# A change to a kernel

A Trainium2 kernel in raw Bass. Each change is traced through the code before it is run; then its result is given, and at the end why.

## The inputs

From the reference program:

~~~python
D_MODEL = 2048
BATCH = 1
SEQ = 512
DEPTH = 1
DEC_BATCH = 8
DEC_SEQ = 8
PAST_LEN = 1024
PAGE_SIZE = 128
HEAD_DIM = 128
POOL_WINDOWS = (2, 4, 8, 16)
POOL_GROUPS = len(POOL_WINDOWS)
POOL_GROUP_WIDTH = D_MODEL // 16
POOL_WIDTH = POOL_GROUPS * POOL_GROUP_WIDTH
POOL_STATE = max(POOL_WINDOWS) - 1
FOX_HEADS = D_MODEL // 256
FOX_WIDTH = FOX_HEADS * HEAD_DIM
MEM_HEADS = 4
MEM_WIDTH = MEM_HEADS * HEAD_DIM
N_MEM = 256
N_BRANCH = 3
IN_COLS = POOL_WIDTH + 3 * FOX_WIDTH + FOX_HEADS + MEM_WIDTH + N_BRANCH * D_MODEL
Q_BLOCK = 128
FORGET_BIAS = 3.0
PEER_HEADS = 8
PEER_N_KEYS = 128
PEER_N_EXPERTS = PEER_N_KEYS * PEER_N_KEYS
PEER_KEY_DIM = 256
PEER_HALF = PEER_KEY_DIM // 2
PEER_TOPK = 16
PEER_BLOCK = 128
RMS_EPS = 1e-6
kernel_name = "pool_fox_mem_peer_hybrid_step"
F32 = jnp.float32
~~~

The reference program's inputs, by name, type and shape:

~~~text
x_prompt: float32 [1, 512, 2048]
x_sample: float32 [8, 8, 2048]
cache_k: float32 [1, 80, 128, 8, 128]
cache_v: float32 [1, 80, 128, 8, 128]
cache_logf: float32 [1, 80, 128, 8]
state_pool: float32 [1, 8, 15, 512]
cache_mem_k: float32 [1, 8, 256, 4, 128]
cache_mem_v: float32 [1, 8, 256, 4, 128]
page_table: int32 [8, 8]
mem_prompt: float32 [1, 256, 2048]
norm_mix_g: float32 [1, 2048]
w_in: float32 [1, 2048, 10248]
b_f: float32 [1, 8]
pool_w: float32 [1, 4, 128, 128]
pool_scale: float32 [1, 512]
mem_norm_g: float32 [1, 2048]
w_mem_k: float32 [1, 2048, 512]
w_mem_v: float32 [1, 2048, 512]
w_up_pool: float32 [1, 512, 2048]
w_up_fox: float32 [1, 1024, 2048]
w_up_mem: float32 [1, 512, 2048]
w_out: float32 [1, 2048, 2048]
norm_ffn_g: float32 [1, 2048]
w_peer_q: float32 [1, 2048, 2048]
peer_subkeys: float32 [1, 8, 2, 128, 128]
peer_u: float32 [1, 16384, 2048]
peer_v: float32 [1, 16384, 2048]
norm_final_g: float32 [2048]
~~~

## The kernel

This version passes the check below. Parts that the changes do not touch are left out, as marked.

~~~python
import numpy as np
from contextlib import ExitStack
import concourse.bass as bass
from concourse import mybir
F32, F32R, I32, U32 = mybir.dt.float32, mybir.dt.float32r, mybir.dt.int32, mybir.dt.uint32
ACT, ALU, AX = mybir.ActivationFunctionType, mybir.AluOpType, mybir.AxisListType
D = 2048
P = 128
KC = D // P
T_P, T_S = 512, 64
T = T_P + T_S
HALF = T // 2
NBLK = 5
ROWS = [128, 128, 128, 128, 64]
DB, DT = 8, 8
FOX, MEM, HD = 8, 4, 128
N_MEM = 256
PAGES, PAGE = 8, 128
# ... lines 19 to 21 left out
SCALE = float(HD) ** -0.5
EPS = 1e-6
# ... lines 24 to 29 stand in the diff
BASE = 16512
O_IDENT, O_SMALL, O_MKT, O_MVTOK, O_GB, O_ATT, O_Z, O_R1 = 0, 512, 1536, 5632, 9728, 17920, 27168, 103200
# ... lines 32 to 38 stand in the diff
    def sem(name):
        live.append(nc.alloc_semaphore(name=name))
        return live[-1]
    def recycle():
        nc.clear_and_free_semaphores(live)
        live.clear()
# ... lines 45 to 50 stand in the diff
        ss, ms, rstd = small[:, 8:13], small[:, 16:21], small[:, 24:29]
        ss_m, ms_m, rstd_m = small[:, 32:34], small[:, 36:38], small[:, 40:42]
        ss2, ms2, rstd2 = small[:, 44:49], small[:, 50:55], small[:, 56:61]
        mk_t = at("mk_t", [P, MEM, N_MEM], F32, O_MKT)
        mv_tok = at("mv_tok", [P, 2, MEM * HD], F32, O_MVTOK)
        g_row = at("g_row", [P, D], F32, O_GB)
        raw = at("w_raw", [P, 4, 1024], F32, O_W)
        w_hi = at("w_hi", [P, 2, 1024], F32R, O_W + 16384)
        w_lo = at("w_lo", [P, 2, 1024], F32R, O_W + 24576)
        acc = ctx.enter_context(nc.psum_tensor("acc", [P, 2, 2, 512], F32))
        tps = ctx.enter_context(nc.psum_tensor("tps", [P, 4, 512], F32))
        def stream_sems(tag):
            return dict(loaded=[sem(f"{tag}_w_loaded{k}") for k in range(4)], hi=sem(f"{tag}_hi_ready"),
                        lo=sem(f"{tag}_lo_ready"), mm=sem(f"{tag}_half_done"),
                        act=sem(f"{tag}_act_drained"), dve=sem(f"{tag}_dve_drained"))
        def load_stripes(sp, w, n, q):
# ... lines 67 to 76 left out
        def split_hi(act, i, s, q):
            for h in range(2):
                j = 2 * s + h
                act.wait_ge(q["loaded"][j % 4], 16 * (i + j // 4 + 1))
                act.wait_ge(q["mm"], 4 * i + j + 1)
                nc.scalar.activation(w_hi[:, h, :], raw[:, j % 4, :], ACT.Copy).then_inc(q["hi"], 1)
        def split_lo(dve, i, s, q):
            for h in range(2):
# ... lines 85 to 87 left out
                nc.vector.tensor_tensor(w_lo[:, h, :], raw[:, j % 4, :], w_hi[:, h, :].bitcast(F32),
                                        ALU.subtract).then_inc(q["lo"], 1)
        def lagged(eng, n, split, drain):
            split(0, 0)
            pairs = (n - 1) // 2
# ... lines 93 to 97 left out
            if n % 2 == 0:
                split(pairs, 1)
                drain(pairs, 0)
# ... lines 101 to 109 stand in the diff
                        dst, first, last_c = out(cc, b, cn) if out else (acc[:, par, b, 0:cn], 0, KC - 1)
                        last = nc.tensor.matmul(dst, l_, r_[:, cc, c0:c0 + cn],
                                                start=(cc == first and p_ == 0),
# ... lines 113 to 137 stand in the diff
            s_tp, s_hi, s_lo = (sem(f"{tag}_{x}") for x in ("transposed", "hi_out", "lo_out"))
            s_x = [sem(f"{tag}_x_loaded{k}") for k in range(2)] if load else None
            with nc.Block() as block:
                @block.sync
                def _(sp):
                    sp.dma_start(g_row[:], g_in.rearrange("(o d) -> o d", o=1).to_broadcast([P, D])).then_inc(s_g, 16)
                    if tag == "mem":
                        for dst, name in ((ident[:], "ident"), (pool_scale, "pool_scale"), (b_f, "b_f")):
                            sp.dma_start(dst, a[name]).then_inc(s_g, 16)
# ... lines 147 to 152 left out
                def _(act):
                    def squares(b):
# ... lines 155 to 220 left out
            def _(sp):
                load_stripes(sp, a["w_mem"], 2 * MEM, q)
                sp.wait_ge(q["act"], 2 + 2 * MEM)
                sp.dma_start(a["mem_out"], mkv_t[:]).then_inc(s_mout, 16)
                sp.wait_ge(s_mout, 16)
# ... lines 226 to 229 left out
            def _(act):
                lagged(act, 2 * MEM, lambda i, s: split_hi(act, i, s, q), lambda i, s: drain_mem(act, i, s))
                act.wait_ge(q["act"], 2 + MEM)
                nc.scalar.activation(mk_t[:], mkv_t[:, 0:MEM, :], ACT.Copy)
# ... lines 234 to 250 left out
        x_hi = at("x_hi", [P, KC, T], F32R, O_R1)
        x_lo = at("x_lo", [P, KC, T], F32R, O_R2)
# ... lines 253 to 268 left out
            def _(sp):
                load_stripes(sp, a["w_z"], NZ, q1)
            @block.scalar
            def _(act):
                lagged(act, NZ, lambda i, s: split_hi(act, i, s, q1), lambda i, s: act_z(act, i, s))
            @block.vector
            def _(dve):
                lagged(dve, NZ, lambda i, s: split_lo(dve, i, s, q1), lambda i, s: dve_z(dve, i, s))
            @block.tensor
            def _(pe):
                multiply_stripes(pe, NZ, x_hi, x_lo, HALVES, q1)
        gate_out = at("gate_out", [P, 2, T], F32, O_GB)
        q2 = stream_sems("gate")
# ... lines 282 to 284 left out
            def _(sp):
                load_stripes(sp, a["w_gate"], NGATE, q2)
# ... lines 287 to 304 left out
            def _(act):
                lagged(act, NGATE, lambda i, s: split_hi(act, i, s, q2), lambda i, s: drain_gate(act, i, s))
            @block.vector
            def _(dve):
                with dve.Fori(0, NGATE // 2) as i:
                    split_lo(dve, i, 0, q2)
                    split_lo(dve, i, 1, q2)
            @block.tensor
            def _(pe):
                multiply_stripes(pe, NGATE, x_hi, x_lo, HALVES, q2, use=("act",))
# ... lines 315 to 343 left out
        s_un, s_st, s_pd, s_ym, s_yo = (sem(f"pool_{x}") for x in ("chain", "state_loaded", "pooled", "mixed", "drained"))
# ... lines 345 to 394 left out
                def link(ins):
                    chain[0] += 1
                    ins.then_inc(s_un, 1)
                    dve.wait_ge(s_un, chain[0])
# ... lines 399 to 735 left out
        bt_hi = at("bt_hi", [P, KC, T], F32R, O_Z)
        bt_lo = at("bt_lo", [P, KC, T], F32R, O_Z + KC * T * 4)
        m_hi = at("m_hi", [P, KC, T], F32R, O_R1)
        m_lo = at("m_lo", [P, KC, T], F32R, O_R2)
# ... lines 740 to 745 left out
            def _(act):
                for g in range(4):
                    nc.scalar.activation(bt_hi[:, 4 * g:4 * g + 4, :], b_t[:, 4 * g:4 * g + 4, :], ACT.Copy).then_inc(s_bh, 1)
            @block.vector
            def _(dve):
                for g in range(4):
                    dve.wait_ge(s_bh, g + 1)
                    nc.vector.tensor_tensor(bt_lo[:, 4 * g:4 * g + 4, :], b_t[:, 4 * g:4 * g + 4, :],
                                            bt_hi[:, 4 * g:4 * g + 4, :].bitcast(F32), ALU.subtract)
        q3 = stream_sems("merge")
        s_gl = [sem(f"gates_loaded{k}") for k in range(2)]
        s_m0, s_m1, s_m2 = sem("pool_branch_taken"), sem("fox_branch_taken"), sem("mem_branch_taken")
        s_mch, s_mrd, s_mh, s_ml = sem("merge_chain"), sem("merged_ready"), sem("merged_hi"), sem("merged_lo")
        with nc.Block() as block:
            @block.sync
            def _(sp):
                load_stripes(sp, a["w_up"], KC, q3)
            @block.gpsimd
            def _(pool):
                for s in range(KC):
                    if s >= 2:
                        pool.wait_ge(s_m2, s)
                    pool.dma_start(g_in[:, s % 2, :, :], gates_dram[3 * s:3 * s + 3, :, :].rearrange("g p t -> p g t")).then_inc(s_gl[s % 2], 16)
            @block.scalar
            def _(act):
                def drain(i, s):
                    act.wait_ge(s_mrd, 2 * i + s + 1)
                    nc.scalar.activation(m_hi[:, bass.ds(2 * i + s, 1), :], merged[:].rearrange("p (o t) -> p o t", o=1), ACT.Copy).then_inc(s_mh, 1)
                lagged(act, KC, lambda i, s: split_hi(act, i, s, q3), drain)
            @block.vector
            def _(dve):
# ... lines 777 to 795 left out
                lagged(dve, KC, lambda i, s: split_lo(dve, i, s, q3), drain)
            @block.tensor
            def _(pe):
                pe.sem_inc(q3["mm"], 2)
                pe.sem_inc(s_m0, 2)
                pe.sem_inc(s_m1, 1)
                pe.sem_inc(s_m2, 1)
                pe.sem_inc(s_ml, 1)
                def one(i, s):
                    par = s % 2
                    def out(cc, b, cn):
                        if cc < 4:
                            return acc[:, par, b, 0:cn], 0, 3
# ... lines 809 to 822 stand in the diff
        recycle()
        O_X1 = O_ATT
        O_T = O_X1 + NBLK * D * 4
        x1 = at("x1", [P, NBLK, D], F32, O_X1)
        mo = at("mo", [P, 2, T], F32, O_T)
        q4 = stream_sems("out")
        s_xl, s_ot, s_oa = sem("x_reloaded"), sem("out_transposed"), sem("out_added")
        with nc.Block() as block:
            @block.sync
            def _(sp):
                load_stripes(sp, a["w_out"], KC, q4)
            @block.gpsimd
            def _(pool):
                pool.dma_start(x1[:, 0:4, :], a["x"][0:T_P, :].rearrange("(b p) d -> p b d", p=P)).then_inc(s_xl, 16)
                pool.dma_start(x1[0:T_S, 4, :], a["x"][T_P:T, :]).then_inc(s_xl, 16)
            @block.scalar
            def _(act):
                def drain(i, s):
                    act.wait_ge(q4["mm"], 4 * i + 2 * s + 4)
                    act.wait_ge(s_ot, 2 * i + s + 1)
                    nc.scalar.activation(mo[:, s % 2, :].rearrange("p (b t) -> p b t", b=2), acc[:, s % 2, :, 0:HALF], ACT.Copy).then_inc(q4["act"], 1)
                lagged(act, KC, lambda i, s: split_hi(act, i, s, q4), drain)
            @block.vector
            def _(dve):
                def drain(i, s):
                    n, par = 2 * i + s, s % 2
                    dve.wait_ge(s_ot, n + 3)
                    dst = x1[:, 0:4, bass.ds(n * P, P)]
                    nc.vector.tensor_tensor(dst, tps[:, 2 * par, :].rearrange("p (b t) -> p b t", b=4), dst, ALU.add)
                    dst = x1[0:T_S, 4, bass.ds(n * P, P)]
                    nc.vector.tensor_tensor(dst, tps[0:T_S, 2 * par + 1, 0:P], dst, ALU.add).then_inc(s_oa, 1)
                dve.wait_ge(s_xl, 32)
# ... lines 855 to 861 stand in the diff
                    for b in range(NBLK):
                        dst = tps[:, 2 * par, b * P:(b + 1) * P] if b < 4 else tps[0:T_S, 2 * par + 1, 0:P]
                        last = nc.tensor.transpose(dst, mo[:, par, b * P:b * P + ROWS[b]], ident[:])
# ... lines 865 to 871 stand in the diff
        hn = at("hn", [P, 2, D], F32, O_T)
        norm_transposed("ffn", NBLK, ROWS, a["norm_ffn_g"], lambda b: x1[0:ROWS[b], b, :], None, h_hi, h_lo, (ss2, ms2, rstd2), hn)
        qp = at("qp", [P, 2 * PH, T], F32, O_T)
        q5 = stream_sems("peerq")
# ... lines 876 to 878 left out
            def _(sp):
                load_stripes(sp, a["w_pq"], 2 * PH, q5)
            @block.scalar
            def _(act):
                lagged(act, 2 * PH, lambda i, s: split_hi(act, i, s, q5), lambda i, s: act_q(act, i, s))
            @block.vector
            def _(dve):
                lagged(dve, 2 * PH, lambda i, s: split_lo(dve, i, s, q5), lambda i, s: dve_q(dve, i, s))
            @block.tensor
            def _(pe):
                multiply_stripes(pe, 2 * PH, h_hi, h_lo, HALVES, q5)
        recycle()
        place = [O_T + 2 * PH * T * 4]
        def then(name, shape, dtype):
            size = int(np.prod(shape[1:])) * 4
# ... lines 894 to 929 stand in the diff
                        n = 4 * b + g
                        bank = acc[:, n % 4 // 2, n % 2, :]
# ... lines 932 to 938 left out
            def _(act):
                for b in range(NBLK + 1):
                    if b < NBLK:
                        if b >= 2:
                            act.wait_ge(s_dd, b - 1)
                        for g in range(4):
# ... lines 945 to 947 left out
                            nc.scalar.activation(sc[0:r, b % 2, 4 * g:4 * g + 4, :],
                                                 acc[0:r, n % 4 // 2, n % 2, :].rearrange("p (k c) -> p k c", k=4), ACT.Copy).then_inc(s_qkc, 1)
                    if b >= 1:
                        r = ROWS[b - 1]
                        act.wait_ge(s_tk, LINKS * (b - 1) + 10)
                        nc.scalar.activation(ebest[0:r], ebest[0:r], ACT.Exp).then_inc(s_ex, 1)
            @block.vector
            def _(dve):
                def topk(b, par, r):
                    count = [0]
                    def link(ins):
                        count[0] += 1
                        ins.then_inc(s_tk, 1)
                        dve.wait_ge(s_tk, LINKS * b + count[0])
# ... lines 962 to 967 stand in the diff
                            link(nc.vector.tensor_tensor(
                                cand[0:r].rearrange("p h (x y) -> p h x y", x=PTOP),
# ... lines 970 to 990 left out
                    for side in range(2):
                        link(nc.vector.tensor_tensor(onehot[0:r], sel_f[0:r, side, :].unsqueeze(2).to_broadcast([r, NEXP, PTOP]),
                                                     iota[0:r].unsqueeze(1).to_broadcast([r, NEXP, PTOP]), ALU.is_equal))
                        oh4 = onehot[0:r].rearrange("p (h k) x -> p h k x", h=PH)
# ... lines 995 to 1121 stand in the diff
    negsel_s = np.zeros((DB, FOX, DB, FOX, DT), np.float32)
    for h in range(FOX):
# ... lines 1124 to 1131 left out
    cnt = np.array([[1.0 / min(t + 1, w) for t in range(16)] for w in WINDOWS], np.float32)
    return {
# ... lines 1134 to 1139 stand in the diff
    import concourse.bacc as bacc
    from concourse.bass_utils import run_bass_kernel_spmd
# ... lines 1142 to 1144 left out
    cols = {}
    o = 0
    for name, n in (("u", pw), ("q", fw), ("k", fw), ("v", fw), ("f", FOX), ("qm", mw), ("g", 3 * D)):
        cols[name] = w_in[:, o:o + n]
# ... lines 1149 to 1151 left out
    arrays = {
# ... lines 1153 to 1165 left out
        "pool_w": np.ascontiguousarray(g["pool_w"][0].transpose(1, 0, 2)),
        "pool_scale": np.ascontiguousarray(g["pool_scale"][0].reshape(4, P).T),
# ... lines 1168 to 1173 stand in the diff
    }
    nc = bacc.Bacc("TRN2", target_bir_lowering=False, num_devices=1)
# ... lines 1176 to 1198 left out
~~~

## The check

Each version is built for the chip and then run in the instruction-level simulator with its race detector on. The run must end, and the outputs must be finite and agree with the reference within bounds. A version can fail by a data race, a semaphore race, a deadlock, NaN or inf, wrong values, a read of memory that it has not written, or a refusal by the build. The simulator fills memory that was never written with NaN and refuses most reads of bytes that still belong to an earlier tile. The race detector takes semaphore waits and drains, with what follows from them, as order. Queue order serves between TensorE's matmuls and transposes, except in the row-tile case below; on another engine it does not order a compute instruction's write after an earlier compute instruction's read, whatever the distance. It also counts as data races, when nothing orders them, two engines on one PSUM bank and 32-partition quadrant, reads included; two matmuls from different row tiles of one tiling mode into one bank and quadrant; and two Pool instructions in which different Q7 cores both read or both write the same 16 partitions, the cores being counted from each operand's start partition. A wait on an engine's compute instruction covers its earlier compute instructions. Most reads of SBUF or PSUM bytes last written under another tensor's name are refused, padding included.

## Change 1, to the kernel above

~~~diff
--- before.py
+++ after.py
@@ -24,6 +24,10 @@
 NEG = -1e30
 PH, PK, PTOP, NKEY = 8, 16, 16, 128
 NEXP = PH * PTOP
+N_EXPERTS = NKEY * NKEY
+NTILE = N_EXPERTS // P
+ND = T - P
+GRP = 8
 Q0, QM0, K0, V0, U0, F0, NZ = 0, 8, 12, 20, 28, 32, 33
 NGATE = 3 * KC
 RING = 6
@@ -32,7 +36,6 @@
 O_R2, O_W = O_R1 + KC * T * 4, O_R1 + 2 * KC * T * 4
 def build(nc, a):
     ctx = ExitStack()
-    names = {}
     def at(name, shape, dtype, offset):
         return nc.alloc_sbuf_tensor_at(name, shape, dtype, offset=BASE + offset)
     live = []
@@ -45,6 +48,8 @@
         nc.all_engine_barrier()
     with ctx:
         gates_dram = nc.dram_tensor("gates_scratch", [NGATE, P, T], F32, kind="Internal").ap()
+        acts_dram = nc.dram_tensor("activations_scratch", [NTILE, P, ND], F32, kind="Internal").ap()
+        route_dram = nc.dram_tensor("routes_scratch", [N_EXPERTS * ND, 1], F32, kind="Internal").ap()
         ident = at("ident", [P, P], F32, O_IDENT)
         small = at("small", [P, 64], F32, O_SMALL)
         b_f, pool_scale = small[0:FOX, 0:1], small[:, 4:8]
@@ -101,9 +106,11 @@
                 drain(pairs, 1)
             else:
                 drain(pairs, 0)
-        def multiply_half(pe, j, par, h, x_hi, x_lo, cols, q, out=None):
+        def multiply_half(pe, par, h, x_hi, x_lo, cols, q, out=None, before=None):
             for c in range(8):
                 cc = 8 * h + c
+                if before:
+                    before(cc)
                 wh, wl = w_hi[:, h, c * P:(c + 1) * P], w_lo[:, h, c * P:(c + 1) * P]
                 for (p_, l_, r_) in ((0, wh, x_hi), (1, wh, x_lo), (2, wl, x_hi)):
                     for b, (c0, cn) in enumerate(cols):
@@ -113,25 +120,28 @@
                                                 stop=(cc == last_c and p_ == 2))
             last.then_inc(q["mm"], 1)
         HALVES = [(0, HALF), (HALF, HALF)]
-        def multiply_stripes(pe, n, x_hi, x_lo, cols, q, use=("act", "dve"), after=None):
-            def one(i, s):
+        def multiply_stripes(pe, n, x_hi, x_lo, cols, q, use=("act", "dve"), between=None):
+            def one(i, s, mid=True):
                 for h in range(2):
                     pe.wait_ge(q["lo"], 4 * i + 2 * s + h + 1)
                     if h == 0:
                         for u in use:
                             pe.wait_ge(q[u], 2 * i + s + 1)
-                    multiply_half(pe, None, s % 2, h, x_hi, x_lo, cols, q)
+                    elif between and mid:
+                        between(i, s - 1)
+                    multiply_half(pe, s % 2, h, x_hi, x_lo, cols, q)
             pe.sem_inc(q["mm"], 2)
             for u in use:
                 pe.sem_inc(q[u], 2)
-            if after is None:
-                with pe.Fori(0, n // 2) as i:
-                    one(i, 0)
-                    one(i, 1)
-                if n % 2:
-                    one(n // 2, 0)
-            else:
-                lagged(pe, n, one, after)
+            one(0, 0, mid=False)
+            pairs = (n - 1) // 2
+            with pe.Fori(0, pairs) as i:
+                one(i, 1)
+                one(i, 2)
+            if n % 2 == 0:
+                one(pairs, 1)
+            if between:
+                between(pairs, (n - 1) % 2)
         def norm_transposed(tag, n_blk, rows, g_in, x_of, load, x_hi, x_lo, stat, xn):
             ss_, ms_, r_ = stat
             s_g, s_sq, s_ms, s_rt, s_r, s_xn = (sem(f"{tag}_{x}") for x in ("g_loaded", "squared", "mean", "root", "rstd", "normed"))
@@ -809,14 +819,12 @@
                         if cc < 12:
                             return tps[:, b, 0:cn], 4, 11
                         return tps[:, 2 + b, 0:cn], 12, KC - 1
+                    def before(cc):
+                        if cc in (0, 4, 12):
+                            pe.wait_ge({0: s_m0, 4: s_m1, 12: s_m2}[cc], 2 * i + s + 1)
                     for h in range(2):
                         pe.wait_ge(q3["lo"], 4 * i + 2 * s + h + 1)
-                        if h == 0:
-                            pe.wait_ge(s_m0, 2 * i + s + 1)
-                            pe.wait_ge(s_m1, 2 * i + s + 1)
-                        else:
-                            pe.wait_ge(s_m2, 2 * i + s + 1)
-                        multiply_half(pe, None, par, h, bt_hi, bt_lo, HALVES, q3, out=out)
+                        multiply_half(pe, par, h, bt_hi, bt_lo, HALVES, q3, out=out, before=before)
                 with pe.Fori(0, KC // 2) as i:
                     one(i, 0)
                     one(i, 1)
@@ -855,7 +863,7 @@
                 lagged(dve, KC, lambda i, s: split_lo(dve, i, s, q4), drain)
             @block.tensor
             def _(pe):
-                def after(i, s):
+                def between(i, s):
                     n, par = 2 * i + s, s % 2
                     pe.wait_ge(q4["act"], n + 3)
                     pe.wait_ge(s_oa, n + 1)
@@ -865,7 +873,7 @@
                     last.then_inc(s_ot, 1)
                 pe.sem_inc(s_ot, 2)
                 pe.sem_inc(s_oa, 2)
-                multiply_stripes(pe, KC, m_hi, m_lo, HALVES, q4, use=("act",), after=after)
+                multiply_stripes(pe, KC, m_hi, m_lo, HALVES, q4, use=("act",), between=between)
         recycle()
         h_hi = at("h_hi", [P, KC, T], F32R, O_R1)
         h_lo = at("h_lo", [P, KC, T], F32R, O_R2)
@@ -894,36 +902,52 @@
             t_ = at(name, shape, dtype, place[0])
             place[0] += (size + 31) // 32 * 32
             return t_
-        eidx = at("eidx", [P, NBLK, NEXP], I32, O_MKT)
-        gate = at("gate", [P, NBLK, NEXP], F32, O_MKT + NBLK * NEXP * 4)
-        sk = then("sk", [P, 2 * PH, NKEY], F32)
-        sc = then("sc", [P, 2, 2 * PH, NKEY], F32)
-        sc_b = then("sc_b", [P, 2 * PH, NKEY], F32)
+        eidx = at("eidx", [P, NEXP, NBLK], I32, O_MKT)
+        route = at("route", [P, NEXP, NBLK], I32, O_MKT + NBLK * NEXP * 4)
+        gate = at("gate", [P, NEXP, NBLK], F32, O_MKT + 2 * NBLK * NEXP * 4)
+        onehot = at("onehot", [P, NEXP, PTOP], F32, O_GB)
+        sc = at("sc", [P, 2, 2 * PH, NKEY], F32, O_W)
+        sc_b = at("sc_b", [P, 2 * PH, NKEY], F32, O_W + 16384)
+        cand2 = at("cand", [P, 2, PH, PTOP * PTOP], F32, O_W)
+        cand_b = at("cand_b", [P, PH, PTOP * PTOP], F32, O_W + 16384)
+        sk = at("sk", [P, 2 * PH, NKEY], F32, O_W + 24576)
+        part = at("part", [P, 2, NEXP], F32, O_W + 32768)
+        zero = at("zero", [P, 512], F32, O_W + 32768 + 1024)
         top = then("top", [P, 2 * PH, PTOP], F32)
         tidx = then("tidx", [P, 2 * PH, PTOP], U32)
         tidx_f = then("tidx_f", [P, 2 * PH, PTOP], F32)
-        cand = then("cand", [P, PH, PTOP * PTOP], F32)
-        cand_b = then("cand_b", [P, PH, PTOP * PTOP], F32)
         best = then("best", [P, PH, PTOP], F32)
         sel = then("sel", [P, PH, PTOP], U32)
         sel_a = then("sel_a", [P, 2, NEXP], U32)
         sel_f = then("sel_f", [P, 2, NEXP], F32)
-        onehot = then("onehot", [P, NEXP, PTOP], F32)
-        part = then("part", [P, 2, NEXP], F32)
         iota = then("iota16", [P, PTOP], F32)
+        tok = then("token", [P, 8], F32)
         ebest = then("ebest", [P, PH, PTOP], F32)
         esum = then("esum", [P, 2, PH], F32)
+        assert place[0] <= O_R1
         s_skl, s_qk, s_qkc, s_dd, s_tk, s_ex = (sem(f"topk_{x}") for x in ("keys_loaded", "scores", "copied", "block_done", "chain", "exps"))
         s_tick = sem("topk_tick")
-        LINKS = 21
+        s_z0, s_z1 = sem("zero_written"), sem("routes_cleared")
+        LINKS = 22
         with nc.Block() as block:
             @block.sync
             def _(sp):
                 sp.dma_start(sk[:], a["subkeys"]).then_inc(s_skl, 16)
                 sp.dma_start(iota[:], a["iota16"]).then_inc(s_skl, 16)
+                sp.dma_start(tok[:], a["token"]).then_inc(s_skl, 16)
+            @block.gpsimd
+            def _(pool):
+                nc.gpsimd.memset(zero[:], 0.0).then_inc(s_z0, 1)
+                nc.gpsimd.memset(route[:], 0).then_inc(s_z0, 1)
+                nc.gpsimd.memset(gate[:], 0.0).then_inc(s_z0, 1)
+                pool.wait_ge(s_z0, 1)
+                cells = route_dram.rearrange("(q p j c) o -> q p j (c o)", q=8, p=P, c=512)
+                for k in range(8):
+                    pool.dma_start(cells[k], zero[:].unsqueeze(1).to_broadcast([P, N_EXPERTS * ND // (8 * P * 512), 512])).then_inc(s_z1, 16)
+                pool.wait_ge(s_z1, 16 * 8)
             @block.tensor
             def _(pe):
-                pe.wait_ge(s_skl, 32)
+                pe.wait_ge(s_skl, 48)
                 for b in range(NBLK):
                     r = ROWS[b]
                     for g in range(4):
@@ -962,6 +986,7 @@
                         dve.sem_inc(s_tick, 1)
                     dve.wait_ge(s_qkc, 4 * b + 4)
                     dve.sem_inc(s_tick, 1)
+                    cand = cand2[:, par]
                     for src, src_b, vals, idx, m in ((sc[0:r, par], sc_b[0:r], top[0:r], tidx[0:r], 2 * PH), (cand[0:r], cand_b[0:r], best[0:r], sel[0:r], PH)):
                         if m == PH:
                             tv = top[0:r].rearrange("p (h two) k -> p h two k", two=2)
@@ -995,127 +1020,311 @@
                         lists = tidx_f[0:r].rearrange("p (h two) k -> p h two k", two=2)[:, :, side, :]
                         link(nc.vector.tensor_tensor(oh4, oh4, lists.unsqueeze(2).to_broadcast([r, PH, PTOP, PTOP]), ALU.mult))
                         link(nc.vector.reduce_sum(part[0:r, side, :], onehot[0:r], AX.X))
-                    nc.vector.scalar_tensor_tensor(out=eidx[0:r, bass.ds(b, 1), :], in0=part[0:r, 0:1, :], scalar=float(NKEY),
-                                                   in1=part[0:r, 1:2, :], op0=ALU.mult, op1=ALU.add)
+                    link(nc.vector.scalar_tensor_tensor(out=eidx[0:r, :, bass.ds(b, 1)], in0=part[0:r, 0, :].unsqueeze(2), scalar=float(NKEY),
+                                                        in1=part[0:r, 1, :].unsqueeze(2), op0=ALU.mult, op1=ALU.add))
+                    nc.vector.tensor_scalar(route[0:r, :, bass.ds(b, 1)], eidx[0:r, :, bass.ds(b, 1)], float(ND), tok[0:r, bass.ds(b, 1)],
+                                            ALU.mult, ALU.add)
                     dve.wait_ge(s_ex, b + 1)
                     link(nc.vector.reduce_sum(esum[0:r, 0, :], ebest[0:r], AX.X))
                     link(nc.vector.reciprocal(esum[0:r, 1, :], esum[0:r, 0, :]))
-                    link(nc.vector.tensor_tensor(gate[0:r, bass.ds(b, 1), :].rearrange("p o (h k) -> p (o h) k", h=PH), ebest[0:r],
+                    link(nc.vector.tensor_tensor(gate[0:r, :, bass.ds(b, 1)].rearrange("p (h k) o -> p h (k o)", h=PH), ebest[0:r],
                                                  esum[0:r, 1, :].unsqueeze(2).to_broadcast([r, PH, PTOP]), ALU.mult))
                     assert count[0] == LINKS
                     dve.sem_inc(s_dd, 1)
-                dve.wait_ge(s_skl, 32)
+                dve.wait_ge(s_skl, 48)
+                dve.wait_ge(s_z0, 3)
                 with dve.Fori(0, 2) as i:
                     topk(2 * i, 0, P)
                     topk(2 * i + 1, 1, P)
                 topk(4, 0, T_S)
         recycle()
-        NSLOT, GRP = 8, 8
-        place[0] = O_T
-        ring = then("ring", [P, NSLOT, D], F32)
-        hrow = then("h_row", [P, D], F32)
-        junk = then("junk", [P, D], F32)
-        y = then("y", [P, D], F32)
-        g_fin = then("g_final", [P, D], F32)
-        dots = then("dots", [P, NEXP], F32)
-        wts = then("weights", [P, NEXP], F32)
-        stage = then("index_stage", [P, 2, GRP], I32)
-        fin = then("fin", [P, 8], F32)
-        s_gf, s_gat = sem("final_g_loaded"), [sem(f"row_gathered{k}") for k in range(NSLOT)]
-        s_used, s_stg, s_dots, s_gel, s_hr, s_fa2, s_fd, s_y, s_w = (sem(f"peer_{x}") for x in (
-            "row_used", "indices_staged", "dots_done", "gelu_done", "h_ready", "final_act", "final_dve", "y_stored", "weights_ready"))
-        s_ptick, s_vtick = sem("gather_tick"), sem("peer_tick")
+        ring = at("ring", [P, 2, D], F32, O_T)
+        hrow = at("h_row", [P, D], F32, O_T + 16384)
+        a_out = at("a_out", [P, 2, ND], F32, O_T + 24576)
+        dots = at("dots", [P, NEXP], F32, O_T + 28672)
+        O_WTS = O_R1 - 1024
+        wts = at("weights", [P, NEXP], F32, O_WTS)
+        stage_e = at("expert_stage", [P, 2, 8], I32, O_WTS + 512)
+        stage_r = at("route_stage", [P, 2, 8], I32, O_WTS + 576)
+        stage_g = at("gate_stage", [P, 2, 8], F32, O_WTS + 640)
+        q6 = stream_sems("peeru")
+        s_gl2, s_hr = sem("ffn_g_reloaded"), sem("h_row_ready")
+        s_st = [sem(f"activations_stored{k}") for k in range(2)]
+        s_gat = [sem(f"u_row_gathered{k}") for k in range(2)]
+        s_used, s_stg, s_sct, s_ptick = sem("u_row_used"), sem("indices_staged"), sem("gates_scattered"), sem("route_tick")
+        s_dots, s_gel = sem("dots_done"), sem("gelu_done")
+        with nc.Block() as block:
+            @block.sync
+            def _(sp):
+                sp.dma_start(g_row[:], a["norm_ffn_g"].rearrange("(o d) -> o d", o=1).to_broadcast([P, D])).then_inc(s_gl2, 16)
+                load_stripes(sp, a["w_peer_u"], NTILE, q6)
+            @block.gpsimd
+            def _(pool):
+                pool.sem_inc(s_used, 2)
+                with pool.Fori(0, NEXP // 2) as i:
+                    for s in range(2):
+                        n = 2 * i + s
+                        pool.wait_ge(s_sct, 64 * n)
+                        pool.wait_ge(s_used, n + 1)
+                        nc.gpsimd.tensor_copy(stage_e[:, s, 0:1], eidx[:, bass.ds(n, 1), 0]).then_inc(s_stg, 1)
+                        nc.gpsimd.tensor_copy(stage_r[:, s, 0:NBLK], route[:, bass.ds(n, 1), :].rearrange("p o b -> p (o b)")).then_inc(s_stg, 1)
+                        nc.gpsimd.tensor_copy(stage_g[:, s, 0:NBLK], gate[:, bass.ds(n, 1), :].rearrange("p o b -> p (o b)")).then_inc(s_stg, 1)
+                        pool.wait_ge(s_stg, 3 * n + 3)
+                        pool.sem_inc(s_ptick, 1)
+                        for b in range(1, NBLK):
+                            r = ROWS[b]
+                            pool.indirect_dma_start(route_dram, bass.IndirectOffsetOnAxis(ap=stage_r[0:r, s, b:b + 1], axis=0),
+                                                    stage_g[0:r, s, b:b + 1], None, compute_op=ALU.add).then_inc(s_sct, 16)
+                        pool.indirect_dma_start(ring[:, s, :], None, a["peer_u"],
+                                                bass.IndirectOffsetOnAxis(ap=stage_e[:, s, 0:1], axis=0)).then_inc(s_gat[s], 16)
+                pool.wait_ge(s_sct, 64 * NEXP)
+            def drain_u(act, i, s):
+                act.wait_ge(q6["mm"], 4 * i + 2 * s + 4)
+                act.wait_ge(s_st[s], 16 * i)
+                nc.scalar.activation(a_out[:, s, :], acc[:, s, 0, 0:ND], ACT.Gelu).then_inc(q6["act"], 1)
+                act.wait_ge(q6["act"], 2 * i + s + 3)
+                act.dma_start(acts_dram[bass.ds(2 * i + s, 1), :, :].rearrange("o p t -> p (o t)"), a_out[:, s, :]).then_inc(s_st[s], 16)
+            @block.scalar
+            def _(act):
+                lagged(act, NTILE, lambda i, s: split_hi(act, i, s, q6), lambda i, s: drain_u(act, i, s))
+                act.wait_ge(s_dots, NEXP)
+                nc.scalar.activation(dots[:], dots[:], ACT.Gelu).then_inc(s_gel, 1)
+                for s in range(2):
+                    act.wait_ge(s_st[s], 16 * NTILE // 2)
+            @block.vector
+            def _(dve):
+                def dot(i, s):
+                    dve.wait_ge(s_gat[s], 16 * i + 16)
+                    nc.vector.scalar_tensor_tensor(out=ring[:, s, :], in0=ring[:, s, :], scalar=1.0, in1=hrow[:], op0=ALU.mult,
+                                                   op1=ALU.mult, accum_out=dots[:, bass.ds(2 * i + s, 1)]).then_inc(s_used, 1)
+                dve.wait_ge(s_gl2, 16)
+                nc.vector.scalar_tensor_tensor(out=hrow[:], in0=x1[:, 0, :], scalar=rstd2[:, 0:1], in1=g_row[:],
+                                               op0=ALU.mult, op1=ALU.mult).then_inc(s_hr, 1)
+                dve.wait_ge(s_hr, 1)
+                lagged(dve, NTILE, lambda i, s: split_lo(dve, i, s, q6), dot)
+                dve.wait_ge(s_used, 2 + NEXP)
+                dve.sem_inc(s_dots, NEXP)
+                dve.wait_ge(s_gel, 1)
+                nc.vector.tensor_tensor(wts[:], dots[:], gate[:, :, 0], ALU.mult)
+            @block.tensor
+            def _(pe):
+                multiply_stripes(pe, NTILE, h_hi, h_lo, [(P, ND)], q6, use=("act",))
+        recycle()
+        NG = NTILE // GRP
+        t_hi = at("tile_hi", [P, 2 * GRP, ND], F32R, O_R1)
+        t_lo = at("tile_lo", [P, 2 * GRP, ND], F32R, O_R1 + 2 * GRP * ND * 4)
+        ring_v = at("ring_v", [P, 2, D], F32, O_R1 + 4 * GRP * ND * 4)
+        out_t = at("out_t", [P, KC, ND], F32, O_T)
+        O_AG = O_T + KC * ND * 4
+        ag = at("act_and_gate", [P, 2, 2, ND], F32, O_AG)
+        hf = at("tile_full", [P, 2, ND], F32, O_AG + 4 * ND * 4)
+        assert O_AG + 6 * ND * 4 <= O_WTS
+        q7 = stream_sems("peerv")
+        s_ag = [sem(f"act_and_gate_loaded{k}") for k in range(2)]
+        s_hm, s_hh, s_hl = sem("tile_product"), sem("tile_hi_ready"), sem("tile_lo_ready")
+        s_clr = sem("out_cleared")
+        s_gat = [sem(f"v_row_gathered{k}") for k in range(2)]
+        s_used, s_stg, s_ptick, s_vt2 = sem("v_row_used"), sem("v_index_staged"), sem("v_tick"), sem("v_add_tick")
+        with nc.Block() as block:
+            @block.sync
+            def _(sp):
+                w = a["w_peer_v"]
+                def load_tile(tile, par):
+                    sp.dma_start(ag[:, par, 0, :], acts_dram[bass.ds(tile, 1), :, :].rearrange("o p t -> p (o t)")).then_inc(s_ag[par], 16)
+                    sp.dma_start(ag[:, par, 1, :], route_dram.rearrange("(n t) o -> n (t o)", t=ND)[bass.ds(tile * P, P), :]).then_inc(s_ag[par], 16)
+                for t_ in range(GRP):
+                    if t_ >= 2:
+                        sp.wait_ge(s_hm, t_ - 1)
+                    load_tile(t_, t_ % 2)
+                    if t_ < 4:
+                        sp.dma_start(raw[:, t_, :], w[t_ * P:(t_ + 1) * P, :]).then_inc(q7["loaded"][t_], 16)
+                def tile_of(i, k):
+                    sp.wait_ge(s_hm, 2 * i + k + GRP - 1)
+                    load_tile(2 * i + k + GRP, k)
+                def halves(i, k):
+                    sp.wait_ge(q7["lo"], 4 * i + k - 3)
+                    sp.dma_start(raw[:, k, :], w[bass.ds((4 * i + k) * P, P), :]).then_inc(q7["loaded"][k], 16)
+                tile_of(0, 0)
+                tile_of(0, 1)
+                with sp.Fori(1, (NTILE - GRP) // 2) as i:
+                    for k in range(4):
+                        halves(i, k)
+                        if k % 2:
+                            tile_of(i, k // 2)
+                with sp.Fori((NTILE - GRP) // 2, NTILE // 2) as i:
+                    for k in range(4):
+                        halves(i, k)
+            @block.gpsimd
+            def _(pool):
+                for k in range(4):
+                    nc.gpsimd.memset(out_t[:, 4 * k:4 * k + 4, :], 0.0).then_inc(s_clr, 1)
+                pool.sem_inc(s_used, 2)
+                with pool.Fori(0, NEXP // 2) as i:
+                    for s in range(2):
+                        n = 2 * i + s
+                        pool.wait_ge(s_used, n + 1)
+                        nc.gpsimd.tensor_copy(stage_e[:, s, 0:1], eidx[:, bass.ds(n, 1), 0]).then_inc(s_stg, 1)
+                        pool.wait_ge(s_stg, n + 1)
+                        pool.sem_inc(s_ptick, 1)
+                        pool.indirect_dma_start(ring_v[:, s, :], None, a["peer_v"],
+                                                bass.IndirectOffsetOnAxis(ap=stage_e[:, s, 0:1], axis=0)).then_inc(s_gat[s], 16)
+            def sweep(eng, before, split, after):
+                def body(i, par, j, build=True, ahead=True):
+                    for s in range(2):
+                        before(i, s, par, j, build)
+                        if s == 0 or ahead:
+                            split(i, s + 1)
+                        after(i, s, par, j, build)
+                split(0, 0)
+                with eng.Fori(0, NG // 2 - 1) as gg:
+                    for par in range(2):
+                        with eng.Fori(0, GRP // 2) as j:
+                            body(GRP * gg + GRP // 2 * par + j, par, j)
+                last = GRP * (NG // 2 - 1)
+                with eng.Fori(0, GRP // 2) as j:
+                    body(last + j, 0, j)
+                with eng.Fori(0, GRP // 2 - 1) as j:
+                    body(last + GRP // 2 + j, 1, j, build=False)
+                body(last + GRP - 1, 1, GRP // 2 - 1, build=False, ahead=False)
+            def slot_of(s, par, j):
+                return bass.ds(GRP * (1 - par) + 2 * j + s, 1)
+            def round_tile(act, tile, par, dst):
+                act.wait_ge(s_hm, tile + 1)
+                nc.scalar.activation(dst, hf[:, par:par + 1, :], ACT.Copy).then_inc(s_hh, 1)
+            @block.scalar
+            def _(act):
+                for t_ in range(GRP):
+                    round_tile(act, t_, t_ % 2, t_hi[:, t_:t_ + 1, :])
+                def before(i, s, par, j, build):
+                    if build:
+                        round_tile(act, 2 * i + s + GRP, s, t_hi[:, slot_of(s, par, j), :])
+                sweep(act, before, lambda i, s: split_hi(act, i, s, q7), lambda *_: None)
+            @block.vector
+            def _(dve):
+                def product(tile, par, loads):
+                    dve.wait_ge(s_ag[par], 32 * loads)
+                    dve.wait_ge(s_hl, tile + 1)
+                    nc.vector.tensor_tensor(hf[:, par, :], ag[:, par, 0, :], ag[:, par, 1, :], ALU.mult).then_inc(s_hm, 1)
+                def rest(tile, par, dst, hi):
+                    dve.wait_ge(s_hh, tile + 1)
+                    nc.vector.tensor_tensor(dst, hf[:, par:par + 1, :], hi.bitcast(F32), ALU.subtract).then_inc(s_hl, 1)
+                dve.sem_inc(s_hl, 2)
+                for t_ in range(GRP):
+                    product(t_, t_ % 2, t_ // 2 + 1)
+                    rest(t_, t_ % 2, t_lo[:, t_:t_ + 1, :], t_hi[:, t_:t_ + 1, :])
+                dve.wait_ge(s_clr, 4)
+                def before(i, s, par, j, build):
+                    if build:
+                        product(2 * i + s + GRP, s, i + 1 + GRP // 2)
+                def after(i, s, par, j, build):
+                    for h in range(2):
+                        dve.wait_ge(q7["mm"], 4 * i + 2 * s + h + 3)
+                        dst = out_t[:, bass.ds(4 * j + 2 * s + h, 1), :] if not isinstance(j, int) else out_t[:, 4 * j + 2 * s + h:4 * j + 2 * s + h + 1, :]
+                        nc.vector.tensor_tensor(dst, acc[:, h, 0:1, 0:ND], dst, ALU.add).then_inc(q7["dve"], 1)
+                    if build:
+                        sl = slot_of(s, par, j)
+                        rest(2 * i + s + GRP, s, t_lo[:, sl, :], t_hi[:, sl, :])
+                    dve.wait_ge(s_gat[s], 16 * i + 16)
+                    dve.wait_ge(s_used, 2 * i + s + 2)
+                    w = wts[:, bass.ds(2 * i + s, 1)] if not isinstance(i, int) else wts[:, 2 * i + s:2 * i + s + 1]
+                    nc.vector.scalar_tensor_tensor(out=x1[:, 0, :], in0=ring_v[:, s, :], scalar=w, in1=x1[:, 0, :],
+                                                   op0=ALU.mult, op1=ALU.add).then_inc(s_used, 1)
+                sweep(dve, before, lambda i, s: split_lo(dve, i, s, q7), after)
+            @block.tensor
+            def _(pe):
+                pe.sem_inc(q7["mm"], 2)
+                pe.sem_inc(q7["dve"], 2)
+                with pe.Fori(0, NG // 2) as gg:
+                    for par in range(2):
+                        with pe.Fori(0, GRP) as j:
+                            for h in range(2):
+                                n = 2 * KC * gg + KC * par + 2 * j + h
+                                pe.wait_ge(q7["lo"], n + 1)
+                                pe.wait_ge(q7["dve"], n + 1)
+                                pe.wait_ge(s_hl, 2 * GRP * gg + GRP * par + GRP + 1)
+                                for c in range(GRP):
+                                    if c == GRP - 1:
+                                        pe.wait_ge(s_hl, 2 * GRP * gg + GRP * par + GRP + 2)
+                                    wh, wl = w_hi[:, h, c * P:(c + 1) * P], w_lo[:, h, c * P:(c + 1) * P]
+                                    t_ = GRP * par + c
+                                    for p_, (l_, r_) in enumerate(((wh, t_hi), (wh, t_lo), (wl, t_hi))):
+                                        last = nc.tensor.matmul(acc[:, h, 0, 0:ND], l_, r_[:, t_, :], start=(c == 0 and p_ == 0),
+                                                                stop=(c == GRP - 1 and p_ == 2))
+                                last.then_inc(q7["mm"], 1)
+        recycle()
+        g_fin = at("g_final", [P, D], F32, O_W)
+        y = at("y", [P, 2, D], F32, O_R1)
+        sq = at("squares", [P, D], F32, O_R1 + 16384)
+        fin = at("fin", [P, 3, 8], F32, O_WTS)
+        s_gf, s_ft, s_fadd, s_fsq, s_fms, s_frt, s_frs, s_fy = (sem(f"final_{x}") for x in (
+            "g_loaded", "transposed", "added", "squared", "mean", "root", "rstd", "normed"))
+        s_ys = [sem(f"y_stored{k}") for k in range(2)]
         with nc.Block() as block:
             @block.sync
             def _(sp):
                 sp.dma_start(g_fin[:], a["norm_final_g"].rearrange("(o d) -> o d", o=1).to_broadcast([P, D])).then_inc(s_gf, 16)
-                def store(b, row, r):
-                    sp.wait_ge(s_fd, 3 * b + 3)
-                    sp.dma_start(a["y"][row, :], y[0:r, :]).then_inc(s_y, 16)
-                with sp.Fori(0, 4) as b:
-                    store(b, bass.ds(b * P, P), P)
-                store(4, slice(T_P, T), T_S)
-                sp.wait_ge(s_y, 16 * NBLK)
-            @block.gpsimd
-            def _(pool):
-                pool.sem_inc(s_used, NSLOT)
-                def gather(b, r):
-                    for t_, table in enumerate(("peer_u", "peer_v")):
-                        with pool.Fori(0, NEXP // (2 * GRP)) as i:
-                            for s in range(2):
-                                n0 = 256 * b + 128 * t_ + 16 * i + 8 * s
-                                pool.wait_ge(s_used, n0 + 1)
-                                nc.gpsimd.tensor_copy(stage[0:r, s, :], eidx[0:r, bass.ds(b, 1), bass.ds(16 * i + 8 * s, GRP)]
-                                                      .rearrange("p o k -> p (o k)")).then_inc(s_stg, 1)
-                                pool.wait_ge(s_stg, 32 * b + 16 * t_ + 2 * i + s + 1)
-                                for k in range(GRP):
-                                    if k:
-                                        pool.wait_ge(s_used, n0 + k + 1)
-                                    pool.sem_inc(s_ptick, 1)
-                                    pool.indirect_dma_start(ring[0:r, k, :], None, a[table],
-                                                            bass.IndirectOffsetOnAxis(ap=stage[0:r, s, k:k + 1], axis=0)).then_inc(s_gat[k], 16)
-                with pool.Fori(0, 4) as b:
-                    gather(b, P)
-                gather(4, T_S)
+                for b, r in enumerate(ROWS):
+                    sp.wait_ge(s_fy, b + 1)
+                    sp.dma_start(a["y"][b * P:b * P + r, :], y[0:r, b % 2, :]).then_inc(s_ys[b % 2], 16)
+                sp.wait_ge(s_ys[0], 48)
+                sp.wait_ge(s_ys[1], 32)
+            @block.tensor
+            def _(pe):
+                for b in range(1, NBLK):
+                    for g in range(4):
+                        n = 4 * (b - 1) + g
+                        if n >= 4:
+                            pe.wait_ge(s_fadd, n - 3)
+                        for c in range(4):
+                            last = nc.tensor.transpose(tps[0:ROWS[b], g, c * P:(c + 1) * P],
+                                                       out_t[:, 4 * g + c, (b - 1) * P:(b - 1) * P + ROWS[b]], ident[:])
+                        last.then_inc(s_ft, 1)
             @block.scalar
             def _(act):
-                def block_of(b, r):
-                    act.wait_ge(s_dots, b + 1)
-                    nc.scalar.activation(dots[0:r], dots[0:r], ACT.Gelu).then_inc(s_gel, 1)
-                    act.wait_ge(s_used, 256 * b + 256 + NSLOT)
-                    nc.scalar.activation(junk[0:r], x1[0:r, bass.ds(b, 1), :].rearrange("p o d -> p (o d)"), ACT.Square,
-                                         accum_out=fin[0:r, 0:1]).then_inc(s_fa2, 1)
-                    act.wait_ge(s_fd, 3 * b + 1)
-                    nc.scalar.activation(fin[0:r, 1:2], fin[0:r, 1:2], ACT.Sqrt).then_inc(s_fa2, 1)
-                with act.Fori(0, 4) as b:
-                    block_of(b, P)
-                block_of(4, T_S)
+                for b, r in enumerate(ROWS):
+                    if b:
+                        act.wait_ge(s_fadd, 4 * b)
+                        act.wait_ge(s_fsq, b)
+                    nc.scalar.activation(sq[0:r], x1[0:r, b, :], ACT.Square, accum_out=fin[0:r, 0, b:b + 1]).then_inc(s_fsq, 1)
+                    act.wait_ge(s_fms, b + 1)
+                    nc.scalar.activation(fin[0:r, 1, b:b + 1], fin[0:r, 1, b:b + 1], ACT.Sqrt).then_inc(s_frt, 1)
             @block.vector
             def _(dve):
-                def row(ap):
-                    return ap.rearrange("p o d -> p (o d)")
-                def block_of(b, r):
-                    xr = row(x1[0:r, bass.ds(b, 1), :])
-                    nc.vector.scalar_tensor_tensor(out=hrow[0:r], in0=xr, scalar=rstd2[0:r, bass.ds(b, 1)], in1=g_row[0:r],
-                                                   op0=ALU.mult, op1=ALU.mult).then_inc(s_hr, 1)
-                    dve.wait_ge(s_hr, b + 1)
-                    dve.sem_inc(s_vtick, 1)
-                    with dve.Fori(0, NEXP // GRP) as i:
-                        for k in range(GRP):
-                            dve.wait_ge(s_gat[k], 512 * b + 16 * i + 16)
-                            ins = nc.vector.scalar_tensor_tensor(out=ring[0:r, k, :], in0=ring[0:r, k, :], scalar=1.0, in1=hrow[0:r], op0=ALU.mult,
-                                                                 op1=ALU.mult, accum_out=dots[0:r, bass.ds(8 * i + k, 1)])
-                            ins.then_inc(s_used, 1)
-                    dve.wait_ge(s_used, 256 * b + 128 + NSLOT)
-                    dve.sem_inc(s_dots, 1)
-                    dve.wait_ge(s_gel, b + 1)
-                    nc.vector.tensor_tensor(wts[0:r], dots[0:r], row(gate[0:r, bass.ds(b, 1), :]), ALU.mult).then_inc(s_w, 1)
-                    dve.wait_ge(s_w, b + 1)
-                    dve.sem_inc(s_vtick, 1)
-                    with dve.Fori(0, NEXP // GRP) as i:
-                        for k in range(GRP):
-                            dve.wait_ge(s_gat[k], 512 * b + 16 * i + 272)
-                            dve.wait_ge(s_used, 256 * b + 128 + 8 * i + k + NSLOT)
-                            nc.vector.scalar_tensor_tensor(out=xr, in0=ring[0:r, k, :], scalar=wts[0:r, bass.ds(8 * i + k, 1)], in1=xr,
-                                                           op0=ALU.mult, op1=ALU.add).then_inc(s_used, 1)
-                    dve.wait_ge(s_fa2, 2 * b + 1)
-                    nc.vector.tensor_scalar(fin[0:r, 1:2], fin[0:r, 0:1], 1.0 / D, EPS, ALU.mult, ALU.add).then_inc(s_fd, 1)
-                    dve.wait_ge(s_fa2, 2 * b + 2)
-                    nc.vector.reciprocal(fin[0:r, 2:3], fin[0:r, 1:2]).then_inc(s_fd, 1)
-                    dve.wait_ge(s_fd, 3 * b + 2)
-                    dve.wait_ge(s_y, 16 * b) if not isinstance(b, int) or b else None
-                    nc.vector.scalar_tensor_tensor(out=y[0:r], in0=xr, scalar=fin[0:r, 2:3], in1=g_fin[0:r], op0=ALU.mult,
-                                                   op1=ALU.mult).then_inc(s_fd, 1)
+                def add(b):
+                    r = ROWS[b]
+                    for g in range(4):
+                        dve.wait_ge(s_ft, 4 * (b - 1) + g + 1)
+                        dst = x1[0:r, b, g * 512:(g + 1) * 512]
+                        nc.vector.tensor_tensor(dst, tps[0:r, g, :], dst, ALU.add).then_inc(s_fadd, 1)
+                def mean(b):
+                    r = ROWS[b]
+                    dve.wait_ge(s_fsq, b + 1)
+                    nc.vector.tensor_scalar(fin[0:r, 1, b:b + 1], fin[0:r, 0, b:b + 1], 1.0 / D, EPS, ALU.mult, ALU.add).then_inc(s_fms, 1)
+                def norm(b):
+                    r = ROWS[b]
+                    dve.wait_ge(s_frt, b + 1)
+                    nc.vector.reciprocal(fin[0:r, 2, b:b + 1], fin[0:r, 1, b:b + 1]).then_inc(s_frs, 1)
+                    dve.wait_ge(s_frs, b + 1)
+                    if b >= 2:
+                        dve.wait_ge(s_ys[b % 2], 16 * (b // 2))
+                    nc.vector.scalar_tensor_tensor(out=y[0:r, b % 2, :], in0=x1[0:r, b, :], scalar=fin[0:r, 2, b:b + 1], in1=g_fin[0:r],
+                                                   op0=ALU.mult, op1=ALU.mult).then_inc(s_fy, 1)
                 dve.wait_ge(s_gf, 16)
-                with dve.Fori(0, 4) as b:
-                    block_of(b, P)
-                block_of(4, T_S)
+                mean(0)
+                for b in range(NBLK):
+                    if b + 1 < NBLK:
+                        add(b + 1)
+                    norm(b)
+                    if b + 1 < NBLK:
+                        mean(b + 1)
 _OUTS = {
     "y": (T, D), "z_out": (P, F0 - K0, T), "mem_out": (P, 2 * MEM, N_MEM), "logf_out": (FOX, T), "state_out": (P, 4, DB, STATE),
 }
 def _half_stripes(w):
     n = w.shape[1] // P
     return np.ascontiguousarray(w.reshape(2, 8, P, n, P).transpose(3, 0, 2, 1, 4)).reshape(n * 2 * P, 1024)
+def _expert_stripes(v):
+    return np.ascontiguousarray(v.reshape(NTILE // GRP, GRP, P, KC, P).transpose(0, 3, 2, 1, 4)).reshape(NTILE // GRP * KC * P, GRP * P)
 def _constants():
     ident = np.eye(P, dtype=np.float32)
     negsel_p = np.zeros((FOX, FOX, P), np.float32)
@@ -1134,6 +1343,7 @@
         "ident": ident, "negsel_p": negsel_p, "negsel_s": negsel_s.reshape(DB * FOX, DB, FOX * DT),
         "smask": smask.reshape(FOX * DT, DB, T_S), "causal": causal,
         "cnt_inv": np.ascontiguousarray(np.broadcast_to(cnt, (P, 4, 16))),
+        "token": np.ascontiguousarray((np.arange(P)[:, None] + (np.arange(8)[None, :] - 1) * P).astype(np.float32)),
         "iota16": np.ascontiguousarray(np.broadcast_to(np.arange(PTOP, dtype=np.float32), (P, PTOP))),
     }
 def kernel(**inputs):
@@ -1168,6 +1378,7 @@
         "b_f": g["b_f"].reshape(FOX, 1),
         "subkeys": np.ascontiguousarray(g["peer_subkeys"][0].transpose(3, 0, 1, 2)).reshape(P, 2 * PH, NKEY),
         "peer_u": g["peer_u"][0], "peer_v": g["peer_v"][0],
+        "w_peer_u": _half_stripes(g["peer_u"][0].T), "w_peer_v": _expert_stripes(g["peer_v"][0]),
         "norm_mix_g": g["norm_mix_g"][0], "mem_norm_g": g["mem_norm_g"][0], "norm_ffn_g": g["norm_ffn_g"][0],
         "norm_final_g": g["norm_final_g"],
         **_constants(),
~~~

### Trace

1. Hunks in order.
- Constants: `N_EXPERTS`=16384, `NTILE`=128, `ND`=448, `GRP`=8; `names` is dropped.
- DRAM scratch `acts_dram` [128,128,448] and `route_dram` [16384·448,1].
- `multiply_half` gains `before`; `multiply_stripes` becomes lagged, with `between`; semaphores `lo`, `mm`, `act`, `dve`.
- Merge: waits on `s_m0`, `s_m1`, `s_m2` move to cc 0, 4, 12.
- Out projection: `after` becomes `between`; `tps`, `mo`, `s_ot`, `s_oa`.
- Top-k: `sc`/`cand2` and `sc_b`/`cand_b` share bytes at `O_W`; new `route`, `tok`, `zero`; `LINKS`=22; Pool clears `route_dram`.
- Block peeru: accumulating scatters into `route_dram`, gathers into `ring`, Gelu into `a_out`.
- Block peerv: `ag`, `hf`, `t_hi`, `t_lo`, `out_t`, `ring_v`.
- Final block: `tps`, `x1`, `y`, `fin`; host arrays.

2. `multiply_stripes`, n=16: `one(0,0)`, then seven trips of `one(i,1)`, `one(i,2)` give stripes 1 to 14, and `one(7,1)` gives 15. `between(i, s-1)` handles the previous stripe and `between(7,1)` the last. Can `between` for stripe n−1 wait on something that needs stripe n's second half? It waits `act >= n+2`, the drain of n−1, which needs `mm >= 2(n-1)+4`, already reached. It comes after the wait on `lo` for h=1 of stripe n, and in `lagged` the split of n precedes the drain of n−1. The DVE drain of n−3, needed by `s_oa >= n`, lies earlier. No cycle forms.

3. Merge: each wait now stands before the first matmul into its bank, with unchanged values. The increments are in lines left out.

4. Top-k aliasing. `cand2[:, par]` covers the 8192 bytes of `sc[:, par]`, and `cand_b` those of `sc_b`. DVE writes `cand` in a linked `tensor_tensor` after the `sc` round, then reads it as `cand`. ScalarE rewrites `sc[b % 2]` after `act.wait_ge(s_dd, b - 1)`, so the DVE of block b−2 is done. The writes to `sc_b` and `cand_b` are in lines left out. `sk` takes `O_W`+24576 to +32768, clear of `sc_b`. One link is added on `eidx`, after link 10, so 22 and the `+ 10` wait agree.

5. The unlinked `tensor_scalar` into `route` reads `eidx` after its link and is covered by later links. Largest index: 16383·448+447 = 7340031, below 2^24. Block 0 gives `tok` = p−128, possibly negative, but the scatters run `range(1, NBLK)`. Block 4: `tok` = 384 to 447, inside `ND`. `route` and `gate` are zeroed first, and DVE waits `s_z0 >= 3`, so rows 64 to 127 of block 4 are defined for the staging copies; `eidx` is read only at block 0. `zero` ends at byte 176928+32768+1024+2048 = 212768, plus `BASE` 229280, under 229376 by 96 bytes.

6. Clearing: 16384·448/(8·128·512) = 14, eight disjoint destinations, and `pool.wait_ge(s_z1, 16 * 8)` precedes the barrier in `recycle`. `pool.wait_ge(s_z0, 1)` can only mean the first memset.

7. Peeru scatters. Trip n issues four accumulating DMAs on `s_sct`; trip n+1 waits for 64(n+1), the full total issued so far, so no other increments can fill it. Within a DMA the tokens differ, so indices are unique. Across b the token ranges differ, so the cells are disjoint in fact. The Trainium skill, "DMA: Bandwidth & Descriptors", states that an accumulating DMA loses updates beside another access of the same bytes. The same cell recurs only for one token across different n, and the 64n wait orders those. The destination operand is the whole `route_dram` each time; how a detector sizes such an access, the Trainium skill does not say.

8. Stage reuse. `stage_e[s]` at trip n was read by gather n−2. `s_used >= n+1`, less the initial 2, means dots 0 to n−2 are done, and dot n−2 waited `s_gat`. `stage_r` is covered by `s_sct`. Gather n+2 into a slot is issued only after dot n, so each `s_gat` has one DMA in flight. `lagged` calls `drain(i,0)` and `drain(i,1)` by the printed tail and the `s % 2` use; 128 dots bring `s_used` to 130 = 2+`NEXP`. The three Pool copies write different tensors.

9. `drain_u`, stripe 2i+s: `s_st[s] >= 16*i` covers the i earlier stores of that slot. `act >= 2i+s+3` is its own Gelu. The end waits for 1024 = 64 stores each. Space: `a_out` spans `O_T`+24576 to +28160 and `dots` starts at +28672; `O_T`=58880, so `dots` ends at 88064. `wts` starts at 102176 and `stage_g` ends at 102880, below `O_R1`. `g_row` is reloaded over `onehot`. `rstd2` is untouched.

10. Peerv, `ag`. Tile t≥2 loads after `s_hm >= t-1`, product t−2 done; `tile_of` waits 2i+k+7 for tile 2i+k+8, the same rule. `product` waits 32·loads: tile 8 is the fifth load of slot 0, and `i+1+4` = 5. Tile 127 is i=59, k=1, inside `Fori(1, 60)`. Does SP block? `halves(i,k)` waits `lo >= 4i+k-3`; `tile_of(1,0)` waits for product 8, made in body 0. `split(0,2)` needs halves 4 and 5, issued before `tile_of(1,0)`. Tile 10 is needed in body 1, after its issue.

11. `hf`. `product(tile)` waits `s_hl >= tile+1`; with the initial 2, rests 0 to tile−2 are done, and `rest(tile-2)` waited on ScalarE's copy. This orders both readers of the slot before the overwrite.

12. `t_hi` against the PE. Stripe m = 2i+s lies in group m//4... correction: a group has 16 halves, 8 stripes, and `j` runs 0 to 3, so i = 4·group+j and m = 8·group+2j+s. `round_tile` in `before` writes slot 8(1−par)+2j+s, which every half of the previous group reads. At group 1, j=0, s=0 (m=8, i=4) ScalarE writes slot 0, read last by half 15 at c=0. Its last wait on `mm` is in `split_hi(3,2)`, halves 16 and 17, with `mm >= 4*3+j+1` for j=4, 5: values 17 and 18. Less the initial 2, 18 means halves 0 to 15 are complete. The overwrite is ordered, exactly. `t_lo` is written in `after` behind `mm >= 4i+2s+h+3` = 20.

13. PE reads. Group 0 waits `s_hl >= 9`, rests 0 to 6, then 10 before c=7. Rest 15 comes in `after` of stripe 7, which waits on halves 14 and 15 only; half 16 then proceeds. `s_hl` covers `t_hi` through `s_hh`. `acc[:, h, 0]` is reused after `dve >= n+1`, the add of half n−2. The index `4j+2s+h` runs 0 to 15, matching `_expert_stripes` row order (group, column chunk). The add of half n into `out_t` follows that of n−16: `mm` for half n implies `dve >= n+1` through the PE, which closes it. `x1[:, 0]` chains on `s_used >= m+2`, the previous add.

14. Space in peerv: `t_hi`, `t_lo` take 28672 each, `ring_v` ends at 73728 past `O_R1`, exactly `O_W`. `O_AG` = 87552, plus 10752 = 98304, below 102176. `w_hi` and `raw` are rewritten under their names before reads.

15. Final block. Transposes into bank g wait `s_fadd >= n-3`. `sq` is rewritten after `s_fsq >= b`. `fin` at `O_WTS` is written before each read: square, mean, root, reciprocal, each behind a wait. `norm(b)` reads `x1[b]` with `s_frt` implying `s_fadd >= 4b`. `y` reuse waits `s_ys`; totals 48 and 32 match blocks 0, 2, 4 and 1, 3. Order `add(1)`, `norm(0)`, `mean(1)` has no cycle.

16. No fault is certain on the printed lines. The riskiest new access is ScalarE's write of `t_hi` slot 0, closed by `act.wait_ge(q["mm"], 4 * i + j + 1)`. Next stand the four concurrent scatters naming one tensor, disjoint by token and ordered across trips by `pool.wait_ge(s_sct, 64 * n)`; a data race report there is possible. Below that comes a build refusal over registers in the nested loops or large semaphore values. The forecast is a pass, with moderate confidence.

Verdict before the run: it passes the check (chance of passing: 52 in 100).

### Result

The version passed the check.

## Why change 1 passed

A near version read memory that it had not written, or went out of bounds:

~~~text
RuntimeError: Attempt to read data for sbuf tensor route_11281 (id: 72) accessed memory that's potentially conflicting with
  - mk_t_51 (line 40, 
~~~

From that version to this one:

~~~diff
--- before.py
+++ after.py
@@ -939,4 +939,6 @@
             def _(pool):
                 nc.gpsimd.memset(zero[:], 0.0).then_inc(s_z0, 1)
+                nc.gpsimd.memset(route[:], 0).then_inc(s_z0, 1)
+                nc.gpsimd.memset(gate[:], 0.0).then_inc(s_z0, 1)
                 pool.wait_ge(s_z0, 1)
                 cells = route_dram.rearrange("(q p j c) o -> q p j (c o)", q=8, p=P, c=512)
@@ -1031,4 +1033,5 @@
                     dve.sem_inc(s_dd, 1)
                 dve.wait_ge(s_skl, 48)
+                dve.wait_ge(s_z0, 3)
                 with dve.Fori(0, 2) as i:
                     topk(2 * i, 0, P)
@@ -1059,9 +1062,8 @@
             def _(pool):
                 pool.sem_inc(s_used, 2)
-                pool.sem_inc(s_sct, 16)
                 with pool.Fori(0, NEXP // 2) as i:
                     for s in range(2):
                         n = 2 * i + s
-                        pool.wait_ge(s_sct, 64 * n + 16)
+                        pool.wait_ge(s_sct, 64 * n)
                         pool.wait_ge(s_used, n + 1)
                         nc.gpsimd.tensor_copy(stage_e[:, s, 0:1], eidx[:, bass.ds(n, 1), 0]).then_inc(s_stg, 1)
@@ -1076,8 +1078,8 @@
                         pool.indirect_dma_start(ring[:, s, :], None, a["peer_u"],
                                                 bass.IndirectOffsetOnAxis(ap=stage_e[:, s, 0:1], axis=0)).then_inc(s_gat[s], 16)
-                pool.wait_ge(s_sct, 64 * NEXP + 16)
+                pool.wait_ge(s_sct, 64 * NEXP)
             def drain_u(act, i, s):
                 act.wait_ge(q6["mm"], 4 * i + 2 * s + 4)
-                act.wait_ge(s_st[s], 16 * i + 16)
+                act.wait_ge(s_st[s], 16 * i)
                 nc.scalar.activation(a_out[:, s, :], acc[:, s, 0, 0:ND], ACT.Gelu).then_inc(q6["act"], 1)
                 act.wait_ge(q6["act"], 2 * i + s + 3)
@@ -1085,11 +1087,9 @@
             @block.scalar
             def _(act):
-                act.sem_inc(s_st[0], 16)
-                act.sem_inc(s_st[1], 16)
                 lagged(act, NTILE, lambda i, s: split_hi(act, i, s, q6), lambda i, s: drain_u(act, i, s))
                 act.wait_ge(s_dots, NEXP)
                 nc.scalar.activation(dots[:], dots[:], ACT.Gelu).then_inc(s_gel, 1)
                 for s in range(2):
-                    act.wait_ge(s_st[s], 16 * NTILE // 2 + 16)
+                    act.wait_ge(s_st[s], 16 * NTILE // 2)
             @block.vector
             def _(dve):
~~~

The weakest place is the Pool staging copy `tensor_copy(stage_r[:, s, 0:NBLK], route[:, bass.ds(n, 1), :]...)`. It reads 128 partitions for all 5 blocks, but `topk(4, 0, T_S)` writes `route[0:r]` with r = 64, so partitions 64 to 127 of block 4 get no DVE write.

`route` takes bytes 4096 to 6656 past `BASE`; `mk_t` takes 1536 to 5632. At n = 0 the block-4 element sits at byte 4112, inside `mk_t`. The deciding rule comes from the message and the check, not from a skill page: most reads of SBUF or PSUM bytes last written under another name are refused. The near version lacked `nc.gpsimd.memset(route[:], 0)`, and its message names `route` against `mk_t`. The reader is not named, but no other printed line reads `route`.

`memset(gate[:], 0.0)` does the same for `gate`, bytes 6656 to 9216, over `mv_tok`; that failure is not run. `dve.wait_ge(s_z0, 3)` puts both memsets before the top-k writes, so they cannot erase results. The earlier kernel needed no memset: it read `eidx[0:r]` and `gate[0:r]` only.

The scatters use `stage_r[0:r, ...]`, so the stale rows would likely be unused on a chip (not run).

The trace in hindsight. Step 5 decided it: it found the unwritten rows 64 to 127 of block 4 and closed them with the memsets and `s_z0 >= 3`. Step 16 ranked the `t_hi` overwrite as riskiest instead; the values 17 and 18 that step 12 gives for it recount correctly.

Step 5 is false in "`eidx` is read only at block 0": the `tensor_scalar` into `route` reads `eidx[0:r]` for all 5 blocks; only the Pool copies keep to block 0.

The result settles, for the simulator only, the doubts of steps 7 and 16: no race report on the four scatters, and no build refusal. Steps 3, 4 and 8 rested on left-out lines: the merge increments, the link count, the loop of `lagged`.

To carry over. When a new tensor is placed over an older one's bytes and a copy reads all its partitions, check that a short last block leaves no rows unwritten under the new name. If a memset fills them, check that a wait orders it before the real writes.
